# A change to a kernel

A Trainium2 kernel in Tile. Each change is traced through the code before it is run; then its result is given, and at the end why.

## The inputs

From the reference program:

~~~python
D_MODEL = 1024
BATCH = 1
SEQ = 1024
DEPTH = 2
D_MIX = D_MODEL
N_MIXERS = 4
D_GROUP = D_MIX // N_MIXERS
MLA_HEADS = 4
MLA_Q_RANK = D_MODEL // 4
MLA_KV_RANK = D_MODEL // 8
MLA_NOPE = 64
MLA_ROPE = 32
MLA_V = D_GROUP // MLA_HEADS
ROPE_THETA = 10000.0
CONV_WIDTH = 3
CONV_CH = D_GROUP
POOL_WINDOWS = (2, 4, 8, 16)
POOL_GROUPS = len(POOL_WINDOWS)
POOL_CH = D_GROUP // POOL_GROUPS
SWA_HEADS = 4
SWA_KV_HEADS = 2
SWA_HEAD_DIM = D_GROUP // SWA_HEADS
SWA_WINDOW = 128
BLOCK = 128
D_FF = -(-8 * D_MODEL // (3 * 256)) * 256
RMS_EPS = 1e-6
IN_SPLITS = (MLA_Q_RANK, MLA_KV_RANK, MLA_ROPE,
             CONV_CH, CONV_CH, CONV_CH,
             D_GROUP,
             SWA_HEADS * SWA_HEAD_DIM,
             SWA_KV_HEADS * SWA_HEAD_DIM,
             SWA_KV_HEADS * SWA_HEAD_DIM)
D_IN = sum(IN_SPLITS)
kernel_name = "hybrid_parallel_mla_conv_pool_swa"
_drawn_inputs = setup_inputs
def setup_inputs(seed: int = 0) -> dict:
    key = jax.random.key(seed)
    ks = jax.random.split(key, 17)
    f32 = jnp.float32
    def dense(k, shape, fan_in):
        return jax.random.normal(k, shape, f32) * fan_in ** -0.5
    def gain(k, shape):
        return 1.0 + 0.05 * jax.random.normal(k, shape, f32)
    return {
        "x": jax.random.normal(ks[0], (BATCH, SEQ, D_MODEL), f32),
        "attn_norm": gain(ks[1], (DEPTH, D_MODEL)),
        "w_in": dense(ks[2], (DEPTH, D_MODEL, D_IN), D_MODEL),
        "mla_q_norm": gain(ks[3], (DEPTH, MLA_Q_RANK)),
        "w_uq": dense(ks[4], (DEPTH, MLA_Q_RANK, MLA_HEADS * (MLA_NOPE + MLA_ROPE)), MLA_Q_RANK),
        "mla_kv_norm": gain(ks[5], (DEPTH, MLA_KV_RANK)),
        "w_ukv": dense(ks[6], (DEPTH, MLA_KV_RANK, MLA_HEADS * (MLA_NOPE + MLA_V)), MLA_KV_RANK),
        "conv_w": dense(ks[7], (DEPTH, CONV_WIDTH, CONV_CH), CONV_WIDTH),
        "pool_w": dense(ks[8], (DEPTH, POOL_GROUPS, POOL_CH, POOL_CH), POOL_CH),
        "pool_scale": gain(ks[9], (DEPTH, D_GROUP)),
        "swa_sinks": 0.5 * jax.random.normal(ks[10], (DEPTH, SWA_HEADS), f32),
        "mix_norm": gain(ks[11], (DEPTH, D_MIX)),
        "w_o": dense(ks[12], (DEPTH, D_MIX, D_MODEL), D_MIX),
        "ffn_norm": gain(ks[13], (DEPTH, D_MODEL)),
        "w_gate_up": dense(ks[14], (DEPTH, D_MODEL, 2 * D_FF), D_MODEL),
        "w_down": dense(ks[15], (DEPTH, D_FF, D_MODEL), D_FF),
        "final_norm": gain(ks[16], (D_MODEL,)),
    }
def setup_inputs(seed=0):
    import zlib
    import numpy as np
    out = dict(_drawn_inputs(seed))
    spreads = {}
    factors = {'mla_q_norm': 2.682}
    for name, (base, spread) in spreads.items():
        noise = np.random.default_rng([zlib.crc32(name.encode()), seed]).standard_normal(out[name].shape)
        drawn = base * np.exp(spread * noise) if base else spread * noise
        out[name] = __import__('jax').numpy.asarray(drawn.astype(out[name].dtype))
    for name, factor in factors.items():
        out[name] = (out[name] * factor).astype(out[name].dtype)
    return out
~~~

## The kernel

This version passes the check below. Parts that the changes do not touch are left out, as marked.

~~~python
import math
from collections import deque
from contextlib import ExitStack
import numpy as np
import concourse.bass as bass
import concourse.tile as tile
from concourse import mybir
from concourse._compat import with_exitstack
F32 = mybir.dt.float32
F32R = mybir.dt.float32r
AF = mybir.ActivationFunctionType
ALU = mybir.AluOpType
AX = mybir.AxisListType
P = 128
D = 1024
S = 1024
L = 2
HT = 512
NK = D // P
# ... lines 20 to 22 left out
HEADS = 4
NOPE = 64
EPS = 1e-6
# ... lines 26 to 29 left out
PC_ATTN, PC_FFN, PC_MIX, PC_QN, PC_KVN, PC_CONV, PC_PS, PC_SINK = 0, 8, 16, 24, 26, 27, 33, 35
# ... lines 31 to 33 left out
class Slots:
# ... lines 35 to 38 left out
    def half(self):
        if self.halves:
            return self.halves.popleft()
        i = self.pairs.popleft()
        self.halves.append(i + 1)
        return i
    def pair(self):
        return self.pairs.popleft()
    def free(self, i):
        if i ^ 1 in self.halves:
            self.halves.remove(i ^ 1)
            self.pairs.append(i & ~1)
        else:
            self.halves.append(i)
    def free_pair(self, i):
        self.pairs.append(i)
    def ap(self, i):
        return self.t[:, i, :]
    def ap2(self, i):
        return self.t[:, i : i + 2, :].rearrange("p a b -> p (a b)")
@with_exitstack
def trunk_kernel(ctx: ExitStack, tc: tile.TileContext, ins, out):
    nc = tc.nc
    act, dve, pe, pool, sp = nc.scalar, nc.vector, nc.tensor, nc.gpsimd, nc.sync
    cpool = ctx.enter_context(tc.tile_pool(name="const", bufs=1))
    wpool = ctx.enter_context(tc.tile_pool(name="w", bufs=2))
    tpool = ctx.enter_context(tc.tile_pool(name="tmp", bufs=6))
    spool = ctx.enter_context(tc.tile_pool(name="small", bufs=16))
    psum = ctx.enter_context(tc.tile_pool(name="ps", bufs=1, space=bass.MemoryType.PSUM))
    dpool = ctx.enter_context(tc.tile_pool(name="dram", bufs=1, space=bass.MemoryType.DRAM))
    arena_r = cpool.tile([P, N_R, HT], F32R, name="arena_r")
    arena_f = cpool.tile([P, N_F, HT], F32, name="arena_f")
    R, F = Slots(arena_r, N_R), Slots(arena_f, N_F)
    def rd(ap):
        return ap.bitcast(F32)
    cst = cpool.tile([P, CC_N], F32, name="cst")
    sp.dma_start(cst, ins["const"])
    par = cpool.tile([P, L * PC_N + NK], F32, name="par")
    sp.dma_start(par, ins["params"])
    ident = cst[:, CC_ID : CC_ID + P]
    ones_r = cpool.tile([P, P], F32R, name="ones_r")
# ... lines 80 to 87 stand in the diff
        if tag == "wide":
            tag = wide[0]
            wide.rotate(-1)
        return psum.tile([P, HT], F32, name=f"ps_{tag}", tag=tag, bufs=PS_BUFS[tag])
    def tmp():
        return tpool.tile([P, HT], F32, name="t2", tag="t2")
    def small(n):
        return spool.tile([P, n], F32, name=f"sm{n}", tag=f"sm{n}")
    def weights(src, n):
        raw = wpool.tile([P, 2 * HT], F32, name="wraw", tag="wraw")
        sp.dma_start(raw[:, :n], src)
        hi = wpool.tile([P, 2 * HT], F32R, name="whi", tag="whi")
        lo = wpool.tile([P, 2 * HT], F32R, name="wlo", tag="wlo")
# ... lines 101 to 106 stand in the diff
            pe.matmul(o, wh, rh, start=start and k == 0, stop=False)
            pe.matmul(o, wh, rl, start=False, stop=False)
            pe.matmul(o, wl, rh, start=False, stop=stop and k == n - 1)
    def split(hi, lo, f, gain=None):
        if gain is None:
            act.copy(hi, f)
            dve.tensor_tensor(out=lo, in0=f, in1=rd(hi), op=ALU.subtract)
        else:
            act.activation(hi, f, AF.Copy, scale=gain)
            dve.scalar_tensor_tensor(
                out=lo, in0=f, scalar=gain, in1=rd(hi), op0=ALU.mult, op1=ALU.subtract
            )
    def half_split(f, gain=None):
        h, l = R.half(), R.half()
        split(R.ap(h), R.ap(l), f, gain)
        return h, l
    class SumSq:
        def __init__(self):
            self.acc = [None, None]
        def add(self, t, f):
            if self.acc[t] is None:
                self.acc[t] = F.half()
                act.activation(F.ap(self.acc[t]), f, AF.Square)
            else:
                q = tmp()
                act.activation(q, f, AF.Square)
                a = F.ap(self.acc[t])
# ... lines 134 to 153 stand in the diff
        dve.tensor_tensor(out=o, in0=a, in1=b, op=ALU.mult)
    def pcol(l, c, rows=slice(0, P)):
        return par[rows, l * PC_N + c : l * PC_N + c + 1]
    hd = slice(0, 64)
    tl = slice(64, 128)
    def enter(load, gain):
        hh = [[None, None] for _ in range(NK)]
        ss = SumSq()
        xf = {}
        for t in range(2):
            for k in range(NK):
                s = F.half()
                sp.dma_start(F.ap(s), load(k, t))
                hh[k][t] = half_split(F.ap(s), gain(k))
                xf[k] = s
            for k in range(NK):
                ss.add(t, F.ap(xf[k]))
                F.free(xf[k])
        return hh, ss
    x_in = ins["xT"]
    hh, ss = enter(lambda k, t: x_in[k, :, t * HT : (t + 1) * HT], lambda k: pcol(0, PC_ATTN + k))
    dve.tensor_copy(e_r, cst[:, CC_E : CC_E + P])
# ... lines 176 to 184 left out
    for l in range(L):
        def proj_w(m):
            return weights(ins["w_in"][l, m], 2 * HT)
        def proj(w, t, tag="mm"):
            p = ps(tag)
            mm3(
                p,
                [
                    (
                        w[0][:, k * P : (k + 1) * P],
                        w[1][:, k * P : (k + 1) * P],
                        R.ap(hh[k][t][0]),
                        R.ap(hh[k][t][1]),
                    )
                    for k in range(NK)
                ],
            )
            return p
        ratt = [None, None]
        def r_of(t):
            if ratt[t] is None:
                ratt[t] = ss.rnorm(t, D)
            return F.ap(ratt[t])
        y = {}
# ... lines 209 to 215 stand in the diff
                f = tmp()
                dve.scalar_tensor_tensor(
                    out=f, in0=pp[t], scalar=0.125, in1=r_of(t), op0=ALU.mult, op1=ALU.mult
                )
                e, o = R.half(), R.half()
                qs[2 * m][t], qs[2 * m + 1][t] = e, o
                act.copy(R.ap(e)[hd], f[hd])
                act.copy(R.ap(o)[tl], f[tl])
                dve.tensor_tensor(
                    out=R.ap(e)[tl], in0=f[hd], in1=rd(R.ap(e)[hd]), op=ALU.subtract
                )
                dve.tensor_tensor(
                    out=R.ap(o)[hd], in0=f[tl], in1=rd(R.ap(o)[tl]), op=ALU.subtract
                )
        kk = [[R.pair(), R.pair()] for _ in range(2)]
        w = proj_w(2)
        pp = [proj(w, t) for t in range(2)]
        for t in range(2):
            f = tmp()
            mul_to(f, pp[t], r_of(t))
            for g, own, oth in ((0, hd, tl), (1, tl, hd)):
# ... lines 237 to 243 left out
        pp = [proj(w, t) for t in range(2)]
# ... lines 245 to 259 left out
        def swa_unit(g, i):
# ... lines 261 to 276 left out
            nm, rs = small(2), small(2)
            for h in range(2):
                c = CC_SWA + (2 * g + h) * 256
                dve.tensor_tensor_reduce(
# ... lines 281 to 283 left out
                    scale=-1.0,
# ... lines 285 to 287 left out
                    accum_out=nm[:, h : h + 1],
                )
            pr = tmp()
            p3 = pr.rearrange("p (h k) -> p h k", h=2)
            for h in range(2):
                act.activation(
# ... lines 294 to 296 left out
                    bias=nm[:, h : h + 1],
                    scale=-1.0,
                    accum_out=rs[:, h : h + 1],
# ... lines 300 to 340 left out
            if i % 2:
                pyv = py.rearrange("p (i h q) -> p i h q", i=2, h=2)
                tt = tmp()
                for h, rows in ((0, hd), (1, tl)):
                    tv = tt[rows, 0:256].rearrange("p (i q) -> p i q", i=2)
                    o = F.ap(y["d"][g][t])[rows, (b - 1) * P : (b + 1) * P]
                    act.copy(tv, pyv[tl, :, h, :])
                    dve.tensor_tensor(
                        out=o.rearrange("p (i q) -> p i q", i=2),
                        in0=pyv[hd, :, h, :],
                        in1=tv,
                        op=ALU.add,
                    )
        units = deque((g, i) for g in range(2) for i in range(NK))
        def swa_some(n):
            for _ in range(n):
                if units:
                    g, i = units.popleft()
                    swa_unit(g, i)
                    if i == NK - 1:
                        for h in range(2):
                            for t in range(2):
                                R.free(qs[2 * g + h][t])
# ... lines 364 to 377 stand in the diff
                f = tmp()
                mul_to(f, pp[t], r_of(t))
                mul_to(F.ap(z + t), F.ap(z + t), f)
            ac = F.pair()
            zf, af = F.ap2(z), F.ap2(ac)
            c = PC_CONV + ct
            act.activation(af, zf, AF.Copy, scale=pcol(l, c + 4))
            for lag, tap in ((1, c + 2), (2, c)):
                dve.scalar_tensor_tensor(
                    out=af[:, lag:],
                    in0=zf[:, : S - lag],
                    scalar=pcol(l, tap),
                    in1=af[:, lag:],
                    op0=ALU.mult,
# ... lines 392 to 398 stand in the diff
                f = tmp()
# ... lines 400 to 467 stand in the diff
                    out=o[rows, lag:], in0=i[rows, lag:], in1=i[rows, : S - lag], op=ALU.add
                )
            lagged(af, uf, 1)
            if ct == 0:
                lagged(bf, af, 2, tl)
                dve.tensor_copy(bf[hd], af[hd])
                src, dst = bf, af
            else:
                lagged(bf, af, 2)
                lagged(af, bf, 4)
                lagged(bf, af, 8, tl)
                dve.tensor_copy(bf[hd], af[hd])
                src, dst = bf, af
            cf = CC_FIX + 16 * ct
            dve.scalar_tensor_tensor(
                out=dst,
                in0=src,
                scalar=cst[:, CC_INVW + ct : CC_INVW + ct + 1],
                in1=uf,
                op0=ALU.mult,
                op1=ALU.subtract,
            )
            sm = small(16)
            mul_to(sm, src[:, :16], cst[:, cf : cf + 16])
            dve.tensor_tensor(out=dst[:, :16], in0=sm, in1=uf[:, :16], op=ALU.subtract)
            for t in range(2):
                h, lo = half_split(dst[:, t * HT : (t + 1) * HT])
                p = ps("mm")
                cs = slice(ct * P, (ct + 1) * P)
                mm3(p, [(wp[0][:, cs], wp[1][:, cs], R.ap(h), R.ap(lo))])
                act.activation(F.ap(y["c"][ct][t]), p, AF.Copy, scale=pcol(l, PC_PS + ct))
                R.free(h)
# ... lines 500 to 522 stand in the diff
            sp.dma_start(F.ap(s), ins["rope_q"][:, t * HT : (t + 1) * HT])
            r = sq_q.rnorm(t, 2 * P)
# ... lines 525 to 530 stand in the diff
        for jj in range(4):
            t = jj // 2
            p = ps("mm")
            for b in range(2):
                j = (jj % 2) * 2 + b
                js = slice(j * P, (j + 1) * P)
                mm3(
                    p[:, b * 256 : (b + 1) * 256],
                    [
                        (
                            R.ap(ckv[t][0])[:, js],
                            R.ap(ckv[t][1])[:, js],
                            wkv[0][:, 256:512],
                            wkv[1][:, 256:512],
                        )
                    ],
                )
            pv = p.rearrange("p (b h d) -> p b h d", b=2, h=4)
            for hp in range(2):
                o = R.ap(va[jj][hp]).rearrange("p (b h c d) -> p b h c d", b=2, h=2, c=2)
                act.copy(o[:, :, :, 0, :], pv[:, :, 2 * hp : 2 * hp + 2, :])
                dve.tensor_tensor(
                    out=o[:, :, :, 1, :],
                    in0=pv[:, :, 2 * hp : 2 * hp + 2, :],
                    in1=rd(o[:, :, :, 0, :]),
                    op=ALU.subtract,
                )
        def v_of(j, h):
# ... lines 559 to 579 stand in the diff
                p,
                [
                    (
                        wq[0][:, h * 256 + m * P : h * 256 + (m + 1) * P],
                        wq[1][:, h * 256 + m * P : h * 256 + (m + 1) * P],
                        R.ap(cq[m][t][0]),
                        R.ap(cq[m][t][1]),
                    )
                    for m in range(2)
                ],
            )
# ... lines 591 to 604 stand in the diff
                for c in range(nch):
                    w_ = HT if c < t else max((b + 1) * P, 256)
                    p = ps("s")
                    pts.append(p)
                    kh = R.ap(kb_[h % 2][0][c])[:, :w_]
                    kl = R.ap(kb_[h % 2][1][c])[:, :w_]
# ... lines 611 to 617 stand in the diff
                        out=n0, in_=pts[0], axis=AX.X, op=ALU.max, negate=True
                    )
                dve.tensor_tensor_reduce(
                    out=pts[t][:, :wd],
                    in0=pts[t][:, :wd],
                    in1=cst[:, CC_TRI + HT - wd : CC_TRI + HT],
                    scale=-1.0,
                    scalar=n0 if nch == 2 else 3.0e38,
                    op0=ALU.add,
                    op1=ALU.min,
                    accum_out=nm,
# ... lines 629 to 638 stand in the diff
                    scale=-1.0,
                    accum_out=rs[:, 0:1],
                )
                if nch == 2:
# ... lines 643 to 658 stand in the diff
                b0 = max(j - 4 * t, 0)
                c0 = b0 * P
                p = ps("t")
# ... lines 662 to 668 stand in the diff
                split(R.ap(th)[:, c0:], R.ap(tlo)[:, c0:], p[:, c0:])
                if b0 == 3:
                    for s in (th, tlo):
                        pool.memset(rd(R.ap(s)[:, 256:384]), 0.0)
                    c0 = 256
                for n, s in enumerate((th, tlo)):
                    pe.matmul(
                        py[:, c0:],
                        v_of(j, h),
                        R.ap(s)[:, c0:],
                        start=j == 0 and n == 0,
                        stop=j == nj - 1 and n == 1,
# ... lines 681 to 731 stand in the diff
                    R.free(kb_[s][n][t])
# ... lines 733 to 788 stand in the diff
                            [
                                (
                                    w[0][:, k * P : (k + 1) * P],
                                    w[1][:, k * P : (k + 1) * P],
                                    R.ap(h2[k][t][0]),
                                    R.ap(h2[k][t][1]),
                                )
                                for k in range(NK)
# ... lines 797 to 809 stand in the diff
                for k in range(NK):
                    for t in range(2):
                        for s in h2[k][t]:
                            R.free(s)
                for t in range(2):
                    F.free(r2[t])
                pl = act.preload_act_table_set("natural_log_exp_and_others")
                if pl is not None:
                    tc.add_manual_dep(
                        pl.ins,
                        last_silu.ins.name,
                        mybir.DependencyInfo(
                            mybir.DependencyClass.NoSync, mybir.DependencyReason.DATA
# ... lines 823 to 859 stand in the diff
        for d in range(NK):
            a = F.ap(x[d][t])
            g = par[:, L * PC_N + d : L * PC_N + d + 1]
            dve.scalar_tensor_tensor(
                out=a, in0=a, scalar=g, in1=F.ap(r), op0=ALU.mult, op1=ALU.mult
            )
            sp.dma_start(out[d, :, t * HT : (t + 1) * HT], a)
def _constants():
    f = np.float32
    inv = f(1) / (f(10000.0) ** (np.arange(0, 32, 2, dtype=f) / f(32)))
    ang = (np.arange(S, dtype=f)[:, None] * inv[None, :]).astype(f).astype(np.float64)
# ... lines 871 to 873 left out
    rope_q = np.concatenate([np.full((64, S), sc, f), cc * sc, ss * sc]).astype(f)
    rope_k = np.concatenate([cc, ss, cc, ss]).astype(f)
# ... lines 876 to 885 left out
    for ct in range(2):
# ... lines 887 to 894 left out
def _layout(i):
# ... lines 896 to 905 left out
    cq, ckv, kr, gb, gc, u, pl, q, k, v = (w[:, :, o[n] : o[n + 1]] for n in range(10))
# ... lines 907 to 916 left out
    kr = np.concatenate([kr, kr[:, :, 16:], kr[:, :, :16]], axis=2)
# ... lines 918 to 923 left out
    a["w_o"] = c(tiles(i["w_o"])).reshape(L, NK, P, D)
# ... lines 925 to 927 left out
    parts, f0 = [], 0
    for nf in CHUNKS:
# ... lines 930 to 934 left out
    for ct in range(2):
# ... lines 936 to 938 left out
    conv = i["conv_w"].reshape(L, 3, 2, P).transpose(3, 0, 1, 2).reshape(P, L, 6)
# ... lines 940 to 957 left out
def kernel(**inputs):
# ... lines 959 to 964 left out
    feeds, ins = {}, {}
    for name, a in arrays.items():
        feeds[f"in_{name}"] = a
        ins[name] = nc.dram_tensor(
# ... lines 969 to 976 left out
~~~

## The check

Each version is built for the chip and then run in the instruction-level simulator with its race detector on. The run must end, and the outputs must be finite and agree with the reference within bounds. A version can fail by a data race, a semaphore race, a deadlock, NaN or inf, wrong values, a read of memory that it has not written, or a refusal by the build. The simulator fills memory that was never written with NaN and refuses most reads of bytes that still belong to an earlier tile. Tile gives a tile its slot at its first write; tiles of one tag take their slots in the order in which the code first writes them, while other ready work may be reordered; a deadlock over slots is found when the kernel is built.

## Change 1, to the kernel above

~~~diff
--- before.py
+++ after.py
@@ -80,8 +80,14 @@
     dve.memset(rd(ones_r), 1.0)
     e_r = cpool.tile([P, P], F32R, name="e_r")
     nsink = cpool.tile([P, L * 4], F32, name="nsink")
+    epst = cpool.tile([P, 3], F32, name="epst")
+    epsc = {}
+    for i, n in enumerate((P, 2 * P, D)):
+        dve.memset(epst[:, i : i + 1], EPS * n / P)
+        epsc[n] = epst[:, i : i + 1]
     act.preload_act_table_set("natural_log_exp_and_others")
     xs = dpool.tile([NK, P, S], F32, name="xs")
+    xp = dpool.tile([NK, P, S], F32, name="xp")
     PS_BUFS = {"mm": 2, "s": 3, "t": 2, "pv": 1}
     wide = deque(["mm", "s", "mm", "s", "t", "s", "t"])
     def ps(tag):
@@ -101,6 +107,14 @@
         act.copy(hi[:, :n], raw[:, :n])
         dve.tensor_tensor(out=lo[:, :n], in0=raw[:, :n], in1=rd(hi[:, :n]), op=ALU.subtract)
         return hi, lo
+    def weights_slots(src, m, n):
+        raw = wpool.tile([P, 2 * HT], F32, name="wraw", tag="wraw")
+        sp.dma_start(raw[:, : m * n].rearrange("p (m n) -> p m n", m=m), src)
+        h, l = R.pair(), R.pair()
+        hi, lo = R.ap2(h)[:, : m * n], R.ap2(l)[:, : m * n]
+        act.copy(hi, raw[:, : m * n])
+        dve.tensor_tensor(out=lo, in0=raw[:, : m * n], in1=rd(hi), op=ALU.subtract)
+        return h, l
     def mm3(o, terms, start=True, stop=True):
         n = len(terms)
         for k, (wh, wl, rh, rl) in enumerate(terms):
@@ -134,20 +148,24 @@
                 dve.tensor_tensor(out=a, in0=a, in1=q, op=ALU.add)
         def rnorm(self, t, n):
             a = F.ap(self.acc[t])
-            h, l = half_split(a)
+            e = epsc[n]
+            h, l = R.half(), R.half()
+            act.activation(R.ap(h), a, AF.Identity, bias=e)
+            dve.scalar_tensor_tensor(
+                out=R.ap(l), in0=a, scalar=e, in1=rd(R.ap(h)), op0=ALU.add, op1=ALU.subtract
+            )
             p = ps("t")
             pe.matmul(p, ones_r, R.ap(h), start=True, stop=False)
             pe.matmul(p, ones_r, R.ap(l), start=False, stop=True)
             R.free(h)
             R.free(l)
-            dve.tensor_scalar(
-                out=a, in0=p, scalar1=1.0 / n, scalar2=EPS, op0=ALU.mult, op1=ALU.add
-            )
             r0, q = tmp(), tmp()
-            act.activation(r0, a, AF.Ln)
+            act.activation(r0, p, AF.Ln, scale=1.0 / n)
             act.activation(r0, r0, AF.Exp, scale=-0.5)
             act.activation(q, r0, AF.Square)
-            dve.scalar_tensor_tensor(out=q, in0=a, scalar=-0.5, in1=q, op0=ALU.mult, op1=ALU.mult)
+            dve.scalar_tensor_tensor(
+                out=q, in0=p, scalar=-0.5 / n, in1=q, op0=ALU.mult, op1=ALU.mult
+            )
             dve.scalar_tensor_tensor(out=a, in0=q, scalar=1.5, in1=r0, op0=ALU.add, op1=ALU.mult)
             return self.acc[t]
     def mul_to(o, a, b):
@@ -209,7 +227,7 @@
         def ytiles(g):
             y[g] = [[F.half() for _ in range(2)] for _ in range(2)]
         qs = [[None, None] for _ in range(4)]
-        for m in range(2):
+        def swa_q(m):
             w = proj_w(m)
             pp = [proj(w, t) for t in range(2)]
             for t in range(2):
@@ -364,14 +382,31 @@
                         for n2 in range(2):
                             R.free_pair(kk[g][n2])
                             R.free(vs[g][n2])
+        def group_scale(g):
+            sg = SumSq()
+            for t in range(2):
+                for c in range(2):
+                    sg.add(t, F.ap(y[g][c][t]))
+                r = sg.rnorm(t, 2 * P)
+                for c in range(2):
+                    a = F.ap(y[g][c][t])
+                    mul_to(a, a, F.ap(r))
+                F.free(r)
+        mixed = {}
+        def group_split(t):
+            for g, order in (("d", 3), ("c", 2), ("b", 1)):
+                for c in range(2):
+                    s = y[g][c][t]
+                    mixed[g, c, t] = half_split(F.ap(s), pcol(l, PC_MIX + 2 * order + c))
+                    F.free(s)
         ytiles("b")
-        for ct in range(2):
+        def conv(ct, n):
             z = F.pair()
             w = proj_w(4 + 3 * ct)
             pp = [proj(w, t) for t in range(2)]
             for t in range(2):
                 mul_to(F.ap(z + t), pp[t], r_of(t))
-            swa_some(3)
+            swa_some(n)
             w = proj_w(5 + 3 * ct)
             pp = [proj(w, t) for t in range(2)]
             for t in range(2):
@@ -392,7 +427,7 @@
                     op1=ALU.add,
                 )
             F.free_pair(z)
-            swa_some(3)
+            swa_some(n)
             w = proj_w(6 + 3 * ct)
             pp = [proj(w, t) for t in range(2)]
             for t in range(2):
@@ -400,68 +435,18 @@
                 mul_to(f, pp[t], r_of(t))
                 mul_to(F.ap(y["b"][ct][t]), F.ap(ac + t), f)
             F.free_pair(ac)
-            swa_some(3)
-        cq = [[None, None], [None, None]]
-        sq_q = SumSq()
-        for m in range(2):
-            w = proj_w(10 + m)
-            pp = [proj(w, t) for t in range(2)]
-            for t in range(2):
-                f = tmp()
-                mul_to(f, pp[t], r_of(t))
-                cq[m][t] = half_split(f, pcol(l, PC_QN + m))
-                sq_q.add(t, f)
-            swa_some(1)
-        ckv = [None, None]
-        sq_kv = SumSq()
-        w = proj_w(12)
-        pp = [proj(w, t) for t in range(2)]
-        for t in range(2):
-            s = F.half()
-            mul_to(F.ap(s), pp[t], r_of(t))
-            sq_kv.add(t, F.ap(s))
-            r = sq_kv.rnorm(t, P)
-            mul_to(F.ap(s), F.ap(s), F.ap(r))
-            F.free(r)
-            ckv[t] = half_split(F.ap(s), pcol(l, PC_KVN))
-            F.free(s)
-        swa_some(1)
-        raw = wpool.tile([P, HT], F32, name="wraw", tag="wraw")
-        sp.dma_start(raw, ins["w_kr"][l])
-        wkr = wpool.tile([P, 2 * HT], F32R, name="whi", tag="whi")
-        rv = raw.rearrange("p (k c) -> p k c", k=NK)
-        wv = wkr.rearrange("p (k h c) -> p k h c", k=NK, h=2)
-        act.copy(wv[:, :, 0, :], rv)
-        dve.tensor_tensor(out=wv[:, :, 1, :], in0=rv, in1=rd(wv[:, :, 0, :]), op=ALU.subtract)
-        krot = []
-        for t in range(2):
-            p = ps("mm")
-            for k in range(NK):
-                for n in range(2):
-                    pe.matmul(
-                        p,
-                        wkr[:, k * P : (k + 1) * P],
-                        R.ap(hh[k][t][n]),
-                        start=k == 0 and n == 0,
-                        stop=k == NK - 1 and n == 1,
-                    )
-            tk = F.half()
-            sp.dma_start(F.ap(tk), ins["rope_k"][:, t * HT : (t + 1) * HT])
-            mul_to(F.ap(tk), F.ap(tk), r_of(t))
-            f = tmp()
-            mul_to(f, p, F.ap(tk))
-            F.free(tk)
-            krot.append(half_split(f))
-        swa_some(1)
+            swa_some(n)
+        swa_q(0)
         ytiles("c")
         wp = weights(ins["pool_w"][l], 2 * P)
         for ct in range(2):
-            w = proj_w(8 + ct) if False else proj_w((13, 14)[ct])
+            w = proj_w(13 + ct)
             pp = [proj(w, t) for t in range(2)]
             u, a, b = F.pair(), F.pair(), F.pair()
             uf, af, bf = F.ap2(u), F.ap2(a), F.ap2(b)
             for t in range(2):
                 mul_to(F.ap(u + t), pp[t], r_of(t))
+            swa_some(4)
             def lagged(o, i, lag, rows=slice(0, P)):
                 dve.tensor_copy(o[rows, :lag], i[rows, :lag])
                 dve.tensor_tensor(
@@ -500,23 +485,65 @@
                 R.free(lo)
             for s in (u, a, b):
                 F.free_pair(s)
+        swa_q(1)
+        conv(0, 3)
         swa_some(len(units))
-        for k in range(NK):
+        cq = [[None, None], [None, None]]
+        sq_q = SumSq()
+        for m in range(2):
+            w = proj_w(10 + m)
+            pp = [proj(w, t) for t in range(2)]
             for t in range(2):
-                for s in hh[k][t]:
-                    R.free(s)
+                f = tmp()
+                mul_to(f, pp[t], r_of(t))
+                cq[m][t] = half_split(f, pcol(l, PC_QN + m))
+                sq_q.add(t, f)
+        ckv = [None, None]
+        sq_kv = SumSq()
+        w = proj_w(12)
+        pp = [proj(w, t) for t in range(2)]
         for t in range(2):
-            F.free(ratt[t])
-        kb_ = [[[R.half() for _ in range(2)] for _ in range(2)] for _ in range(2)]
+            s = F.half()
+            mul_to(F.ap(s), pp[t], r_of(t))
+            sq_kv.add(t, F.ap(s))
+            r = sq_kv.rnorm(t, P)
+            mul_to(F.ap(s), F.ap(s), F.ap(r))
+            F.free(r)
+            ckv[t] = half_split(F.ap(s), pcol(l, PC_KVN))
+            F.free(s)
+        raw = wpool.tile([P, HT], F32, name="wraw", tag="wraw")
+        sp.dma_start(raw, ins["w_kr"][l])
+        wkr = wpool.tile([P, 2 * HT], F32R, name="whi", tag="whi")
+        rv = raw.rearrange("p (k c) -> p k c", k=NK)
+        wv = wkr.rearrange("p (k h c) -> p k h c", k=NK, h=2)
+        act.copy(wv[:, :, 0, :], rv)
+        dve.tensor_tensor(out=wv[:, :, 1, :], in0=rv, in1=rd(wv[:, :, 0, :]), op=ALU.subtract)
+        kb_ = [[[None, None], [None, None]] for _ in range(2)]
         for t in range(2):
             p = ps("mm")
+            for k in range(NK):
+                for n in range(2):
+                    pe.matmul(
+                        p,
+                        wkr[:, k * P : (k + 1) * P],
+                        R.ap(hh[k][t][n]),
+                        start=k == 0 and n == 0,
+                        stop=k == NK - 1 and n == 1,
+                    )
+            tk = F.half()
+            sp.dma_start(F.ap(tk), ins["rope_k"][:, t * HT : (t + 1) * HT])
+            mul_to(F.ap(tk), F.ap(tk), r_of(t))
+            f = tmp()
+            mul_to(f, p, F.ap(tk))
+            F.free(tk)
+            kr = half_split(f)
+            p = ps("t")
             for n in range(2):
-                pe.matmul(p, e_r, R.ap(krot[t][n]), start=n == 0, stop=n == 1)
+                pe.matmul(p, e_r, R.ap(kr[n]), start=n == 0, stop=n == 1)
+                R.free(kr[n])
             for s in range(2):
-                hi, lo = R.ap(kb_[s][0][t])[tl], R.ap(kb_[s][1][t])[tl]
-                split(hi, lo, p[tl])
-            R.free(krot[t][0])
-            R.free(krot[t][1])
+                kb_[s][0][t], kb_[s][1][t] = R.half(), R.half()
+                split(R.ap(kb_[s][0][t])[tl], R.ap(kb_[s][1][t])[tl], p[tl])
         tq = []
         for t in range(2):
             s = F.half()
@@ -525,6 +552,17 @@
             mul_to(F.ap(s), F.ap(s), F.ap(r))
             F.free(r)
             tq.append(s)
+        group_scale("d")
+        group_scale("c")
+        conv(1, 0)
+        group_scale("b")
+        for k in range(NK):
+            for t in range(2):
+                for s in hh[k][t]:
+                    R.free(s)
+        for t in range(2):
+            F.free(ratt[t])
+        group_split(0)
         wq = weights(ins["w_uq"][l], 2 * HT)
         wkv = weights(ins["w_ukv"][l], HT)
         va = [[R.half() for _ in range(2)] for _ in range(4)]
@@ -559,21 +597,14 @@
             o = R.ap(va[j // 2][h // 2])
             c = (j % 2) * 256 + (h % 2) * P
             return o[:, c : c + P]
-        ytiles("a")
-        pk = {}
-        def keys(h):
-            s = h % 2
+        y["a"] = [[None, None], [None, None]]
+        def keys(hp):
+            cs = slice(hp * P, (hp + 1) * P)
             for t in range(2):
-                if s == 0:
-                    p = pk[t] = ps("mm")
-                    cs = slice((h // 2) * P, (h // 2 + 1) * P)
-                    mm3(p, [(wkv[0][:, cs], wkv[1][:, cs], R.ap(ckv[t][0]), R.ap(ckv[t][1]))])
-                else:
-                    p = pk[t]
-                own = hd if s == 0 else tl
-                hi, lo = R.ap(kb_[s][0][t])[hd], R.ap(kb_[s][1][t])[hd]
-                act.copy(hi, p[own])
-                dve.tensor_tensor(out=lo, in0=p[own], in1=rd(hi), op=ALU.subtract)
+                p = ps("mm")
+                mm3(p, [(wkv[0][:, cs], wkv[1][:, cs], R.ap(ckv[t][0]), R.ap(ckv[t][1]))])
+                for s, own in ((0, hd), (1, tl)):
+                    split(R.ap(kb_[s][0][t])[hd], R.ap(kb_[s][1][t])[hd], p[own])
         def queries(h, t):
             p = ps("mm")
             mm3(
@@ -591,14 +622,20 @@
             f = tmp()
             mul_to(f, p, F.ap(tq[t]))
             return half_split(f)
-        def scores(h, t):
-            q = queries(h, t)
+        def scores(h, t, q):
             pr = []
+            own = [F.half(), F.half(), F.half()]
+            diag = ((own[0], 0), (own[1], 0), (own[0], P), (own[2], 0))
             for b in range(4):
                 i = 4 * t + b
                 bs = slice(b * P, (b + 1) * P)
-                chunks = [F.half() for _ in range(t + 1)]
                 nch = t + 1
+                wd = (b + 1) * P
+                s, c = diag[b]
+                chunks = [F.ap(s)[:, c : c + wd]]
+                if t:
+                    own.append(F.half())
+                    chunks.insert(0, F.ap(own[-1]))
                 rs = small(2)
                 nm = small(1)
                 pts = []
@@ -611,7 +648,6 @@
                     pe.matmul(p[:, :w_], R.ap(q[0])[:, bs], kh, start=True, stop=False)
                     pe.matmul(p[:, :w_], R.ap(q[0])[:, bs], kl, start=False, stop=False)
                     pe.matmul(p[:, :w_], R.ap(q[1])[:, bs], kh, start=False, stop=True)
-                wd = (b + 1) * P
                 if nch == 2:
                     n0 = small(1)
                     dve.tensor_reduce(
@@ -629,10 +665,10 @@
                 )
                 if nch == 2:
                     act.activation(
-                        F.ap(chunks[0]), pts[0], AF.Exp, bias=nm, scale=1.0, accum_out=rs[:, 1:2]
+                        chunks[0], pts[0], AF.Exp, bias=nm, scale=1.0, accum_out=rs[:, 1:2]
                     )
                 act.activation(
-                    F.ap(chunks[t])[:, :wd],
+                    chunks[t],
                     pts[t][:, :wd],
                     AF.Exp,
                     bias=nm,
@@ -643,16 +679,15 @@
                     dve.tensor_tensor(out=rs[:, 0:1], in0=rs[:, 0:1], in1=rs[:, 1:2], op=ALU.add)
                 dve.reciprocal(rs[:, 0:1], rs[:, 0:1])
                 for c in range(nch):
-                    n = HT if c < t else wd
-                    a = F.ap(chunks[c])[:, :n]
+                    a = chunks[c]
                     dve.tensor_scalar(
                         out=a, in0=a, scalar1=rs[:, 0:1], scalar2=None, op0=ALU.mult
                     )
                 pr.append(chunks)
             R.free(q[0])
             R.free(q[1])
-            return pr
-        def mix_values(h, t, pr):
+            return pr, own
+        def mix_values(h, t, pr, own):
             py = ps("pv")
             nj = 4 * t + 4
             for j in range(nj):
@@ -662,7 +697,7 @@
                 for b in range(b0, 4):
                     pe.transpose(
                         p[:, b * P : (b + 1) * P],
-                        F.ap(pr[b][j // 4])[:, (j % 4) * P : (j % 4 + 1) * P],
+                        pr[b][j // 4][:, (j % 4) * P : (j % 4 + 1) * P],
                         ident,
                     )
                 th, tlo = R.half(), R.half()
@@ -681,51 +716,65 @@
                     )
                 R.free(th)
                 R.free(tlo)
-            for ch in pr:
-                for s in ch:
-                    F.free(s)
+            for s in own:
+                F.free(s)
+            if y["a"][h // 2][t] is None:
+                y["a"][h // 2][t] = F.half()
             rows = hd if h % 2 == 0 else tl
             tt = tmp()
             act.copy(tt[rows], py[tl])
             dve.tensor_tensor(
                 out=F.ap(y["a"][h // 2][t])[rows], in0=py[hd], in1=tt[rows], op=ALU.add
             )
-        mixed = {}
-        def group_norm(g, order):
-            sg = SumSq()
-            mixed[g] = [[None, None], [None, None]]
+        def out_part(d, t):
+            w = weights(ins["w_o"][l, d, :, 2 * P :], 6 * P)
+            s = F.half()
+            src = x_in[d] if l == 0 else xs[d]
+            sp.dma_start(F.ap(s), src[:, t * HT : (t + 1) * HT])
+            p = ps("mm")
+            terms = []
+            for k in (4, 5, 2, 3, 0, 1):
+                hl = mixed["bcd"[k // 2], k % 2, t]
+                ks = slice(k * P, (k + 1) * P)
+                terms.append((w[0][:, ks], w[1][:, ks], R.ap(hl[0]), R.ap(hl[1])))
+            mm3(p, terms)
+            dve.tensor_tensor(out=F.ap(s), in0=F.ap(s), in1=p, op=ALU.add)
+            sp.dma_start(xp[d][:, t * HT : (t + 1) * HT], F.ap(s))
+            F.free(s)
+        parts = deque((d, t) for t in range(2) for d in range(NK))
+        def out_some(n):
+            for _ in range(n):
+                d, t = parts.popleft()
+                out_part(d, t)
+                if d == NK - 1:
+                    for g in "dcb":
+                        for c in range(2):
+                            for s in mixed.pop((g, c, t)):
+                                R.free(s)
+                    if t == 0:
+                        group_split(1)
+        steps = ((0, 0), (0, 1), (1, 0), (1, 1), (2, 0), (2, 1), (3, 1), (3, 0))
+        prev = None
+        keys(0)
+        qn = queries(*steps[0])
+        for n, (h, t) in enumerate(steps):
+            if n == 4:
+                keys(1)
+            q = qn
+            if n + 1 < len(steps):
+                qn = queries(*steps[n + 1])
+            pr = scores(h, t, q)
+            if prev:
+                mix_values(*prev)
+            prev = (h, t, *pr)
+            out_some(2)
+        mix_values(*prev)
+        for sl in cq + [ckv]:
             for t in range(2):
-                for c in range(2):
-                    sg.add(t, F.ap(y[g][c][t]))
-                r = sg.rnorm(t, 2 * P)
-                for c in range(2):
-                    a = F.ap(y[g][c][t])
-                    mul_to(a, a, F.ap(r))
-                    mixed[g][c][t] = half_split(a, pcol(l, PC_MIX + 2 * order + c))
-                    F.free(y[g][c][t])
-                F.free(r)
-        prev = None
-        group_norm("d", 3)
-        for h in range(HEADS):
-            keys(h)
-            for t in range(2):
-                pr = scores(h, t)
-                if prev:
-                    mix_values(*prev)
-                prev = (h, t, pr)
-            if h == 0:
-                group_norm("b", 1)
-            if h == 3:
-                for m in range(2):
-                    for t in range(2):
-                        for s in cq[m][t]:
-                            R.free(s)
-                for t in range(2):
-                    for s in ckv[t]:
-                        R.free(s)
-                    F.free(tq[t])
-                group_norm("c", 2)
-        mix_values(*prev)
+                for s in sl[t]:
+                    R.free(s)
+        for t in range(2):
+            F.free(tq[t])
         for s in range(2):
             for n in range(2):
                 for t in range(2):
@@ -733,56 +782,80 @@
         for jj in range(4):
             for hp in range(2):
                 R.free(va[jj][hp])
-        group_norm("a", 0)
-        ks = [(g, c) for g in ("d", "b", "c", "a") for c in range(2)]
-        kw = {"a": 0, "b": 1, "c": 2, "d": 3}
+        wa = []
+        for n in range(2):
+            src = ins["w_o"][l, 4 * n : 4 * n + 4, :, : 2 * P].rearrange("d p n -> p d n")
+            wa.append(weights_slots(src, 4, 2 * P))
         x = [[None, None] for _ in range(NK)]
         h2 = [[None, None] for _ in range(NK)]
         ss2 = SumSq()
-        for d in range(NK):
-            w = weights(ins["w_o"][l, d], 2 * HT)
-            for t in range(2):
-                s = x[d][t] = F.half()
-                src = x_in[d] if l == 0 else xs[d]
-                sp.dma_start(F.ap(s), src[:, t * HT : (t + 1) * HT])
+        sg = SumSq()
+        for t in (1, 0):
+            for d in range(NK):
+                x[d][t] = F.half()
+                sp.dma_start(F.ap(x[d][t]), xp[d][:, t * HT : (t + 1) * HT])
+            for c in range(2):
+                sg.add(t, F.ap(y["a"][c][t]))
+            r = sg.rnorm(t, 2 * P)
+            ma = []
+            for c in range(2):
+                a = F.ap(y["a"][c][t])
+                mul_to(a, a, F.ap(r))
+                ma.append(half_split(a, pcol(l, PC_MIX + c)))
+                F.free(y["a"][c][t])
+            F.free(r)
+            for d in range(NK):
                 p = ps("wide")
-                mm3(
-                    p,
-                    [
-                        (
-                            w[0][:, (2 * kw[g] + c) * P : (2 * kw[g] + c + 1) * P],
-                            w[1][:, (2 * kw[g] + c) * P : (2 * kw[g] + c + 1) * P],
-                            R.ap(mixed[g][c][t][0]),
-                            R.ap(mixed[g][c][t][1]),
-                        )
-                        for g, c in ks
-                    ],
-                )
-                a = F.ap(s)
+                wh, wl = (R.ap2(i) for i in wa[d // 4])
+                terms = []
+                for c in range(2):
+                    o = (d % 4) * 2 * P + c * P
+                    ks = slice(o, o + P)
+                    terms.append((wh[:, ks], wl[:, ks], R.ap(ma[c][0]), R.ap(ma[c][1])))
+                mm3(p, terms)
+                a = F.ap(x[d][t])
                 dve.tensor_tensor(out=a, in0=a, in1=p, op=ALU.add)
+                h2[d][t] = half_split(a, pcol(l, PC_FFN + d))
                 ss2.add(t, a)
-                if d == NK - 1 and t == 1:
-                    pass
-        for g, c in ks:
-            for t in range(2):
-                for s in mixed[g][c][t]:
+            for hl in ma:
+                for s in hl:
                     R.free(s)
-        for d in range(NK):
-            for t in range(2):
-                h2[d][t] = half_split(F.ap(x[d][t]), pcol(l, PC_FFN + d))
-        r2 = [ss2.rnorm(t, D) for t in range(2)]
+        for pair in wa:
+            for i in pair:
+                R.free_pair(i)
+        r2 = [None, None]
+        def r2_of(t):
+            if r2[t] is None:
+                r2[t] = ss2.rnorm(t, D)
+            return F.ap(r2[t])
         last = l == L - 1
         ss = SumSq()
         hh = [[None, None] for _ in range(NK)]
         ff0 = 0
+        def down(w, o, acts, d, t):
+            p = ps("wide")
+            mm3(
+                p,
+                [
+                    (
+                        w[0][:, o + n * P : o + (n + 1) * P],
+                        w[1][:, o + n * P : o + (n + 1) * P],
+                        R.ap(hl[t][0]),
+                        R.ap(hl[t][1]),
+                    )
+                    for n, hl in enumerate(acts)
+                ],
+            )
+            a = F.ap(x[d][t])
+            dve.tensor_tensor(out=a, in0=a, in1=p, op=ALU.add)
         for ci, nf in enumerate(CHUNKS):
             acts = []
             for f_ in range(ff0, ff0 + nf):
                 sil = [None, None]
-                both = []
+                both = [None, None]
                 for gu in range(2):
                     w = weights(ins["w_gu"][l, f_, gu], 2 * HT)
-                    for t in range(2):
+                    for t in (1, 0):
                         p = ps("wide")
                         mm3(
                             p,
@@ -797,13 +870,13 @@
                             ],
                         )
                         f = tmp()
-                        mul_to(f, p, F.ap(r2[t]))
+                        mul_to(f, p, r2_of(t))
                         if gu == 0:
                             last_silu = act.activation(f, f, AF.Silu)
                             sil[t] = f
                         else:
                             dve.tensor_tensor(out=f, in0=f, in1=sil[t], op=ALU.mult)
-                            both.append(half_split(f))
+                            both[t] = half_split(f)
                 acts.append(both)
             final_chunk = ci == len(CHUNKS) - 1
             if final_chunk:
@@ -823,37 +896,42 @@
                         ),
                         reason="table set",
                     )
-            for d in range(NK):
+            ws = []
+            for d in range(0, NK, 2 if final_chunk else 1):
                 o = ff0 * D * P + d * nf * P * P
-                src = ins["w_dn"][l, o : o + nf * P * P].rearrange("(p n) -> p n", p=P)
-                w = weights(src, nf * P)
+                m = 2 if final_chunk else 1
+                src = ins["w_dn"][l, o : o + m * nf * P * P]
+                src = src.rearrange("(m p n) -> p m n", m=m, p=P)
+                if final_chunk:
+                    i, j = weights_slots(src, m, nf * P)
+                    ws.append((i, j))
+                    continue
+                w = weights(src[:, 0, :], nf * P)
                 for t in range(2):
-                    p = ps("wide")
-                    mm3(
-                        p,
-                        [
-                            (
-                                w[0][:, n * P : (n + 1) * P],
-                                w[1][:, n * P : (n + 1) * P],
-                                R.ap(acts[n][t][0]),
-                                R.ap(acts[n][t][1]),
-                            )
-                            for n in range(nf)
-                        ],
-                    )
-                    a = F.ap(x[d][t])
-                    dve.tensor_tensor(out=a, in0=a, in1=p, op=ALU.add)
-                    if final_chunk:
+                    down(w, 0, acts, d, t)
+            if final_chunk:
+                for t in range(2):
+                    for d in range(NK):
+                        i, j = ws[d // 2]
+                        down((R.ap2(i), R.ap2(j)), (d % 2) * nf * P, acts, d, t)
+                        a = F.ap(x[d][t])
                         if not last:
                             hh[d][t] = half_split(a, pcol(l + 1, PC_ATTN + d))
                             sp.dma_start(xs[d][:, t * HT : (t + 1) * HT], a)
                         ss.add(t, a)
                         if not last:
                             F.free(x[d][t])
-            for both in acts:
-                for hl in both:
-                    for s in hl:
-                        R.free(s)
+                        if t == 1 and d % 2:
+                            R.free_pair(i)
+                            R.free_pair(j)
+                    for both in acts:
+                        for s in both[t]:
+                            R.free(s)
+            else:
+                for both in acts:
+                    for hl in both:
+                        for s in hl:
+                            R.free(s)
             ff0 += nf
     for t in range(2):
         r = ss.rnorm(t, D)
~~~

### Trace

1. Hunks in diff order.
 - Setup: adds `epst` [P,3], `epsc`, and the DRAM tile `xp`.
 - `weights_slots`: `wraw` plus two R pairs in place of `whi`/`wlo`.
 - `rnorm`: EPS moves into the split; `p` (tag "t") is read by Ln and by DVE.
 - `swa_q(m)` replaces the loop; `group_scale` and `group_split` are new; `conv(ct, n)` becomes a function.
 - cq, ckv and `w_kr` move after the pool; `krot` goes; conv(1, 0) comes later.
 - `keys(hp)` does two heads; `queries` runs one step ahead; `scores` packs its chunks in `own`.
 - `out_part` adds w_o products for groups b, c, d inside the attention loop, with `weights` (tags `wraw`, `whi`, `wlo`) and `ps("mm")`.
 - The tail uses `wa` for group a; the FFN's `w_gu` order is t = 1, 0; the last chunk holds its weights in R pairs.

2. `rnorm` arithmetic. Does EPS come out right? The bias is `EPS * n / P`, and the ones matmul sums 128 partitions, giving sum + n*EPS. `scale=1.0 / n` yields mean + EPS. The correction is p*(-0.5/n)*r0², then (q + 1.5)*r0, the former formula. The keys P, 2P and D cover `rnorm(t, P)`, `rnorm(t, 2 * P)` and `rnorm(t, D)`. The low part is (a + e) - hi, matching its high part. `epst` columns are written by `dve.memset` before any read. The DVE instructions on `p` have one PSUM tensor input each. Values close.

3. Sliding-window order. `swa_q(0)` fills qs[0] and qs[1]. The pool loop calls `swa_some(4)` twice, units (0,0) to (0,7), which need heads 0 and 1 only. After `swa_q(1)`, conv(0, 3) requests nine units with eight left; `if units:` guards the ninth. `group_scale("d")` follows `swa_some(len(units))`. The order holds.

4. w_o indexing. `ins["w_o"][l, d, :, 2 * P :]` is [128, 768], so `6 * P` matches. Terms k = 4,5 / 2,3 / 0,1 select d, c, b through `"bcd"[k // 2]`, and b is order 1 at columns 256 to 511 of the full row, slice columns 0 to 255. `weights_slots(src, 4, 2 * P)` fills 1024 columns, exactly one pair; d = 5, c = 1 reads offset 1*256 + 128 = 384, block m = 1 of the second group. This closes.

5. Arena counts in attention. `scores(h, 1)` takes 3 + 4 = 7 F halves, two steps live make 14, with 2 of `tq` and 3 of y["a"] 19 at n = 6. At n = 3: 7 + 3, six t = 1 tiles of b, c, d, 2 of `tq`, 2 of y["a"], 20. The earlier code held 4 + 8 probability halves, 12 y tiles and 2 `tq`, 26 at head 0. F has room. The packed diagonals also fit: `own[0]` takes columns 0:128 for b = 0 and 128:512 for b = 2, disjoint. R's total depends on `N_R`, which is left out; no claim rests on it.

6. `wpool` slots across attention. The pool is `wpool = ctx.enter_context(tc.tile_pool(name="w", bufs=2))`, and `weights` creates `whi` and `wlo` without another `bufs`, so each tag has two slots. Before the loop:
 `wq = weights(ins["w_uq"][l], 2 * HT)`
 `wkv = weights(ins["w_ukv"][l], HT)`
 These take both `whi` slots and both `wlo` slots once `wkr` and older tiles are released. How long do they live? `queries` reads `wq[0]` and `wq[1]`; its last call is at n = 6, for `steps[7]`. `keys(1)` reads `wkv[0][:, cs]` with cs = 128:256, at n = 4. So neither tile can be released before n = 4.

7. Who asks for a third tile? At n = 0 the loop runs `scores`, skips `mix_values` because `prev` is None, then `out_some(2)`. That calls `out_part(0, 0)`, whose first line is `w = weights(ins["w_o"][l, d, :, 2 * P :], 6 * P)`. Its `wraw` slot can free, since raw tiles are read only by the copy and the subtract. Its first write to the new `whi` is `act.copy(hi[:, :n], raw[:, :n])`, which needs a slot held by `wq` or `wkv`. The earlier code made no `weights` call between `wkv` and the end of the head loop.

8. Could reordering save it by running `keys(1)` early, releasing `wkv`? Other ready work may move, but tiles of one tag get their first writes in code order. `keys(1)` writes `p = ps("mm")`. `out_part(0, 0)` also does `p = ps("mm")`, and stands earlier in the code. Its first write is a matmul reading `w[0][:, ks]`, which is the unwritten `whi`. So the "mm" tile of `keys(1)` cannot be first written before the "mm" tile of `out_part(0, 0)`. The same bars every later `queries`: `queries(2, 0)` at n = 1 has an "mm" tile behind it too, though `queries(0, 1)` at n = 0 precedes it and can run.

9. The cycle: the `whi` of `out_part(0, 0)` waits for the release of `wq` or `wkv`; release of `wkv` waits for the `keys(1)` matmuls; those wait for the "mm" first write of `out_part(0, 0)`; that waits for its `whi`. Through `wq` the cycle is the same, by way of `queries` from n = 1 to n = 6. Does the second "mm" buffer help? No: the order of first writes binds, whatever the buffer count. Could `wkv` be spent already, at the `va` products? No: those read columns 256:512, and `keys(1)` still reads 128:256 of the same tile. No schedule breaks it.

10. Remaining places. `xp` is written by `out_part` for all 16 (d, t) over eight steps of two, then read as `xp[d]` in the tail; same names, same halves. `group_split(1)` follows (7, 0) at n = 3, before part (0, 1) at n = 4. `both[t]` is indexed by t, so `R.ap(hl[t][0])` matches despite the 1, 0 order. In the last chunk `weights_slots` needs 2*nf*128 ≤ 1024, so nf ≤ 4; `CHUNKS` is left out and this stays open. It lies behind the cycle in the slot scheduling.

11. Weighing. Arithmetic, indexing and F slots close. Steps 6 to 9 give a circular wait in layer 0 at the first `out_part`, certain on every schedule: two `whi` slots, both held by tiles read later in the loop, and a third tile whose consumer precedes those reads in the order of tag "mm". The forecast is a deadlock over slots, found when the kernel is built.

Verdict before the run: it deadlocks (chance of passing: 4 in 100).

### Result

The version deadlocked.

~~~text
DeadlockException: Deadlock detected!
Tile whi_2135 (needed by I-2137, InstTensorCopy from kernel.py::107) is waiting for a slot of tag 'whi' (without tag= or offset=, a tile's tag is its name) of pool 'w' (bufs=2); all of that tag's slots are held by whi_2001, whi_2007.
Tile wraw_2312 (needed by I-2313, InstDMACopy from kernel.py::104) is waiting for a slot of tag 'wraw' (without tag= or offset=, a tile's tag is its name) of pool 'w' (bufs=2); all of that tag's slots are held by wraw_2133, wraw_2161.
Tile ps_t_2438 (needed by I-2439, InstMatmult from kernel.py::698) is waiting for a slot of tag 't' of pool 'ps' (bufs=2); all of that tag's slots are held by ps_t_2420, ps_t_2429.
If the tiles on a line above must be live at the same time, raise bufs= for their tag or give some of them another tag.
  line 1050, in kernel: with _tile.TileContext(nc) as tc:
~~~

## Trying a fix

Steps 6 to 9 found it: `whi_2135`, the first `out_part` weight, waits at line 107 for a `whi` slot that `whi_2001` and `whi_2007`, likely `wq` and `wkv`, hold. The `wraw` and `ps_t` lines follow from that wait. The long-lived weights need storage outside `wpool`.

~~~diff
--- before.py
+++ after.py
@@ -564,6 +564,8 @@
             F.free(ratt[t])
         group_split(0)
-        wq = weights(ins["w_uq"][l], 2 * HT)
-        wkv = weights(ins["w_ukv"][l], HT)
+        wqs = weights_slots(ins["w_uq"][l].rearrange("p (m n) -> p m n", m=2), 2, HT)
+        wkvs = weights_slots(ins["w_ukv"][l].rearrange("p (m n) -> p m n", m=2), 2, 2 * P)
+        wq = [R.ap2(i) for i in wqs]
+        wkv = [R.ap2(i) for i in wkvs]
         va = [[R.half() for _ in range(2)] for _ in range(4)]
         for jj in range(4):
@@ -770,4 +772,6 @@
             out_some(2)
         mix_values(*prev)
+        for i in wqs + wkvs:
+            R.free_pair(i)
         for sl in cq + [ckv]:
             for t in range(2):
~~~

`wq` and `wkv` move to four R pairs, so `out_part` finds both `whi` and `wlo` slots recyclable. R then peaks at 52 halves: 28 for `cq`, `ckv`, `kb_` and `va`, 12 mixed, 4 queries, 8 weights. The build already reached 54 while `hh`, `cq`, `ckv`, `kb_` and an `rnorm` split were live, so the arena holds it. At least seven whole pairs are free there. The risk is a hidden fault in left-out layouts or the later hunks. Chance of passing: 87 in 100.

The patched version passed the check.

The run confirms that four R pairs for `wq` and `wkv` end the circular wait and that the arena has room; the patched version was not run on a chip. The patch cures the fault for the check, and `out_part` keeps its place in the loop. It gives up eight R halves through the head loop, two of them unused, since each of the two `wkv` pairs holds 512 of 1024 columns. The true N_R stays unknown.

## Why change 1 failed

The rule that decides the case comes from the check's text: tiles of one tag are first written in the order in which the code writes them. The limit of two slots comes from `bufs=2` in the code.

The old kernel had the same two long-lived tiles, but made no `weights` call inside the head loop, so nothing asked for a third `whi` while they were still to be read.

On a chip. The build stops while the instructions are being ordered, so no program exists and nothing reaches a chip.

The trace in hindsight. The forecast of the trace was right, by the real cause. Steps 6 to 9 decided it. One slip: step 8 says "`queries(2, 0)` at n = 1", but `steps[2]` is (1, 0), so the call at n = 1 is `queries(1, 0)`; `queries(2, 0)` is called at n = 3. The cycle is unaffected. The `wraw` line of the message names a later tile: the two `wraw` slots are held by `wraw_2133`, whose copy is the one that waits for `whi_2135`, and by `wraw_2161` after it, so `wraw_2312` finds none free. Steps 5 and 10 left `N_R` and `CHUNKS` open; the patched version leaves their lines alone and passes, so both suffice for this check, even with eight more R halves held in the head loop.

To carry over. When a change adds a call to a rotating-pool helper inside a loop, count the tiles of that tag that were loaded before the loop and are still read in later trips, then check whether another tag's first-write order, or data that itself waits for the new tile, bars those reads from going first.
